# A change to a kernel

A Trainium2 kernel in raw Bass. Each change is traced through the code before it is run; then its result is given, and at the end why.

## The inputs

From the reference program:

~~~python
D_MODEL = 1024
BATCH = 1
SEQ = 512
DEPTH = 2
N_META = 16
BLOCK = 128
EPS = 1e-6
FOX_HEADS = 8
FOX_HEAD_DIM = 64
MLA_HEADS = 8
MLA_Q_RANK = 256
MLA_KV_RANK = 128
MLA_NOPE_DIM = 64
MLA_ROPE_DIM = 32
MLA_V_DIM = 64
ROPE_THETA = 10000.0
SWA_Q_HEADS = 8
SWA_KV_HEADS = 2
SWA_HEAD_DIM = 64
WINDOW = 128
N_BRANCH = 3
BRANCH_WIDTH = FOX_HEADS * FOX_HEAD_DIM
D_FF = 2816
CONV_WIDTH = 3
IN_SPLITS = (FOX_HEADS * FOX_HEAD_DIM, FOX_HEADS * FOX_HEAD_DIM, FOX_HEADS * FOX_HEAD_DIM, FOX_HEADS,
             MLA_Q_RANK, MLA_KV_RANK, MLA_ROPE_DIM,
             SWA_Q_HEADS * SWA_HEAD_DIM, SWA_KV_HEADS * SWA_HEAD_DIM, SWA_KV_HEADS * SWA_HEAD_DIM,
             N_BRANCH * D_MODEL)
IN_WIDTH = sum(IN_SPLITS)
kernel_name = 'hybrid_fox_mla_swa_convffn'
_drawn_inputs = setup_inputs
def setup_inputs(seed: int = 0) -> dict:
    key = jax.random.key(seed)
    ks = jax.random.split(key, 23)
    f32 = jnp.float32
    nrm = lambda k, shape, s: jax.random.normal(k, shape, f32) * s
    gain = lambda k, shape: 1.0 + 0.1 * jax.random.normal(k, shape, f32)
    return {
        'x': nrm(ks[0], (BATCH, SEQ, D_MODEL), 1.0),
        'meta_tokens': nrm(ks[1], (N_META, D_MODEL), 1.0),
        'norm1_g': gain(ks[2], (DEPTH, D_MODEL)),
        'w_in': nrm(ks[3], (DEPTH, D_MODEL, IN_WIDTH), D_MODEL ** -0.5),
        'fox_forget_b': 3.0 + 0.1 * jax.random.normal(ks[4], (DEPTH, FOX_HEADS), f32),
        'fox_q_g': gain(ks[5], (DEPTH, FOX_HEAD_DIM)),
        'fox_k_g': gain(ks[6], (DEPTH, FOX_HEAD_DIM)),
        'mla_q_a_g': gain(ks[7], (DEPTH, MLA_Q_RANK)),
        'mla_w_q_up': nrm(ks[8], (DEPTH, MLA_Q_RANK, MLA_HEADS * (MLA_NOPE_DIM + MLA_ROPE_DIM)), MLA_Q_RANK ** -0.5),
        'mla_kv_a_g': gain(ks[9], (DEPTH, MLA_KV_RANK)),
        'mla_w_kv_up': nrm(ks[10], (DEPTH, MLA_KV_RANK, MLA_HEADS * (MLA_NOPE_DIM + MLA_V_DIM)), MLA_KV_RANK ** -0.5),
        'mla_q_g': gain(ks[11], (DEPTH, MLA_NOPE_DIM + MLA_ROPE_DIM)),
        'mla_k_g': gain(ks[12], (DEPTH, MLA_NOPE_DIM + MLA_ROPE_DIM)),
        'swa_q_g': gain(ks[13], (DEPTH, SWA_HEAD_DIM)),
        'swa_k_g': gain(ks[14], (DEPTH, SWA_HEAD_DIM)),
        'swa_sinks': nrm(ks[15], (DEPTH, SWA_Q_HEADS), 0.5),
        'w_branch': nrm(ks[16], (DEPTH, N_BRANCH, BRANCH_WIDTH, D_MODEL), BRANCH_WIDTH ** -0.5),
        'w_o': nrm(ks[17], (DEPTH, D_MODEL, D_MODEL), D_MODEL ** -0.5),
        'norm2_g': gain(ks[18], (DEPTH, D_MODEL)),
        'ffn_w_up': nrm(ks[19], (DEPTH, D_MODEL, 2 * D_FF), D_MODEL ** -0.5),
        'ffn_conv_w': nrm(ks[20], (DEPTH, CONV_WIDTH, 2 * D_FF), CONV_WIDTH ** -0.5),
        'ffn_conv_b': nrm(ks[21], (DEPTH, 2 * D_FF), 0.02),
        'ffn_w_down': nrm(ks[22], (DEPTH, D_FF, D_MODEL), D_FF ** -0.5),
    }
def setup_inputs(seed=0):
    import zlib
    import numpy as np
    out = dict(_drawn_inputs(seed))
    spreads = {}
    factors = {'fox_forget_b': 31.056,
     'mla_q_a_g': 4.684,
     'mla_kv_a_g': 2.97,
     'mla_q_g': 4.521,
     'mla_k_g': 4.714,
     'swa_q_g': 2.956,
     'swa_k_g': 2.999,
     'swa_sinks': 26.602,
     'ffn_conv_b': 2.684,
     'fox_k_g': 3.095}
    for name, (base, spread) in spreads.items():
        noise = np.random.default_rng([zlib.crc32(name.encode()), seed]).standard_normal(out[name].shape)
        drawn = base * np.exp(spread * noise) if base else spread * noise
        out[name] = jnp.asarray(drawn.astype(out[name].dtype))
    for name, factor in factors.items():
        out[name] = (out[name] * factor).astype(out[name].dtype)
    return out
~~~

## The kernel

This version passes the check below. Parts that the changes do not touch are left out, as marked.

~~~python
import concourse.bass as bass
import numpy as np
from concourse import mybir
F32 = mybir.dt.float32
F32R = mybir.dt.float32r
ALU = mybir.AluOpType
ACT = mybir.ActivationFunctionType
P = 128
D = 1024
DEPTH = 2
SEQ = 512
META = 16
T = META + SEQ
TH = T // 2
TK = T + 2
KD = D // P
HEADS = 8
HD = 64
ROPE = 32
MQ = HD + ROPE
D_FF = 2816
FT = D_FF // P
EPS = 1e-6
NEG = -1.0e30
BIG = 3.0e38
PAIRS = HEADS // 2
MAX_PLACE = (None, 0, 2, 1)
FOX, MLA, SWA = range(3)
JOBS = [(FOX, p) for p in range(PAIRS)] + [(SWA, p) for p in range(PAIRS)] + [(MLA, p) for p in range(PAIRS)]
FIRST_JOB = {FOX: 0, SWA: PAIRS, MLA: 2 * PAIRS}
BLK = 8
CW = BLK * P
RAW, SPLIT = 2, 3
AHEAD = 2
OT_RING = 6
G_RING = 4
PT_RING = 3
ZERO_FIRST = [0 + n * 2 for n in range(10)]
ZERO_STEP = 2
OFF = np.cumsum([0, 512, 512, 512, 8, 256, 128, 32, 512, 128, 128])
O_FQ, O_FK, O_FV, O_FF, O_CQ, O_CKV, O_KR, O_SQ, O_SK, O_SV, O_GATE = (int(v) for v in OFF)
PC_N1, PC_N2 = 0, 8
PC_FQ, PC_FK, PC_QA, PC_KVA, PC_MQ, PC_MK, PC_SQ, PC_SK, PC_MKN = 16, 17, 18, 20, 21, 22, 23, 24, 25
GAINS = 26
PC_FB = 26
PC_SINK = 27
PC_SB = 35
PC_CW = 43
PC_CB = PC_CW + 3 * 2 * FT
PC_ALL = PC_CB + 2 * FT
WIDE = 528
SWM = META + 2 * P
CC_ID = 0
CC_ONE = CC_ID + P
CC_PAIR = CC_ONE + P
CC_GF = CC_PAIR + P
CC_ZERO = CC_GF + GAINS
CC_FIRST = CC_ZERO + 1
CC_CS = CC_FIRST
CC_WIDE = CC_CS + T
CC_SWM = CC_WIDE + WIDE
CC_BAND = CC_SWM + SWM
CC_TRI = CC_BAND + 1
CC_T0 = CC_BAND + 2 * P
CC_ALL = CC_T0 + SEQ
MEAN_OF = {"fq": HD, "fk": HD, "sq": HD, "sk": HD, "cq": 2 * P, "ckv": P, "mq": MQ, "mk": MQ}
NORMED = ("fq", "fk", "sq", "sk", "cq", "ckv", "mq", "mk")
BLOCKS = {"ff": KD, "fq": KD, "fk": KD, "fv": KD, "cq": KD, "ckv": KD, "sq": KD, "sk": KD, "sv": KD,
          "mq": 2, "mk": 1, "mv": 1, "g": KD, "y": PAIRS}
G_STORED_IN_H = {4: 0, 5: 1, 6: 4, 7: 5}
Y_LAST = [4, 5, 6, 7, 0, 1, 2, 3]
STAT_LAG = 2
NORM_LAG = 4
RS_LEAD = 17
BEGIN = [65, 94, 122, 161, 192, 222, 250, 282, 319, 354, 384, 429]
ORDER = 'fk0 gF0 fv0 fq1 fk1 gF1 fk2 fq2 fv1 fk3 fv2 fq3 gF2 sq0 sk gF3 fv3 gF4 sq1 sq2 sv gF6 gF5 yF0 gF7 cq0 cq1 yF1 sq3 yF2 yF3 ckv yF4 yF6 mq0 yF5 mv0 mq1 yF7 gS0 mk0 gS2 mv1 mq2 gS1 gS3 mq3 yS0 mk1 yS1 mq4 gS4 mv2 mq5 yS2 gS5 mk2 gS6 mq6 yS3 gS7 mq7 yS4 yS7 yS5 mk3 gM0 mv3 gM6 gM4 yS6 gM1 gM5 gM7 gM2 gM3'
M_LEAD = 25
M_STEP = 1.8
NT_LEAD = 4
ST_HEAD = 7
PV_LAG = 2
ST_END = 13
ZEROS = 10
ZERO_AT = 17
FIRST_STAT = 1
FIRST_LEAD = 16
FIRST_STEP = 0.8
START = [12, 16, 4, 18, 21, 26, 11]
LAG = {('dve', 'layer stat'): 1, ('dve', 'M'): 1, ('dve', 'MM'): 1, ('act', 'O'): -1, ('pool', 'high'): 2, ('act', 'head copy'): 1, ('act', 'tanh'): -1, ('dve', 'rope2'): 1, ('dve', 'decay'): 1, ('dve', 'rope'): 2, ('act', 'inverse'): 4, ('dve', 'heads'): 2, ('act', 'VT'): -1, ('dve', 'join'): 1, ('dve', 'VT'): 1, ('pe', 'MM'): 1, ('dve', 'turn'): 1}
LATE = {'sk': 2, 'cq': 2, 'fv': 1}
def constants():
    c = np.zeros((P, CC_ALL), np.float32)
    i = np.arange(P)[:, None]
    c[:, CC_ID:CC_ID + P] = np.eye(P)
    c[:, CC_ONE:CC_ONE + P] = 1.0
    c[:HD, CC_PAIR:CC_PAIR + HD] = 1.0
    c[HD:, CC_PAIR + HD:CC_PAIR + P] = 1.0
    half = ROPE // 2
    freqs = np.float32(10000.0) ** (-np.arange(half, dtype=np.float32) / np.float32(half))
    ang = (np.arange(T, dtype=np.float32)[:, None] * freqs[None, :]).T.astype(np.float32)
    cos, sin = np.cos(ang), np.sin(ang)
    c[:, CC_CS:CC_CS + T] = 1.0
    c[HD:MQ, CC_CS:CC_CS + T] = np.concatenate([cos, cos])
    c[MQ:P, CC_CS:CC_CS + T] = np.concatenate([-sin, sin])
    c[:, CC_WIDE + WIDE - P:CC_WIDE + WIDE] = np.where(np.arange(P)[None, :] <= i, 0.0, NEG)
    j = np.arange(2 * P)[None, :]
    c[:, CC_SWM + META:CC_SWM + SWM] = np.where((j > i) & (j <= i + P), 0.0, NEG)
    c[:, CC_BAND:CC_BAND + 2 * P] = np.where((j - 1 - i >= 0) & (j - 1 - i < P), 0.0, NEG)
    q = META + np.arange(SEQ)[None, :]
    dist = q - (i - 1)
    c[:, CC_T0:CC_ALL] = np.where((i <= META) | ((dist >= 0) & (dist < P)), 0.0, NEG)
    def factor(n, extra=1.0):
        return -extra / (2.0 * n)
    f = c[:, CC_GF:CC_GF + GAINS]
    f[:, PC_N1:PC_N1 + 2 * KD] = factor(D)
    f[:, PC_FQ] = f[:, PC_SQ] = factor(HD, HD ** -0.5)
    f[:, PC_FK] = f[:, PC_SK] = factor(HD)
    f[:, PC_QA:PC_QA + 2] = factor(2 * P)
    f[:, PC_KVA] = factor(P)
    f[:, PC_MQ] = factor(MQ, MQ ** -0.5)
    f[:, PC_MK] = f[:, PC_MKN] = factor(MQ)
    return c
def position_rows():
    out = np.zeros((1 + HEADS, 2, TK), np.float32)
    out[0, 0] = 1.0
    out[0, 1, 0:T] = np.arange(T)
    for h in range(HEADS):
        slope = 2.0 ** -(h + 1)
        out[1 + h, 0, 1:T + 1] = slope * np.arange(T)
        out[1 + h, 1, 1:T + 1] = -slope
    return out
class Signal:
    def __init__(self, nc, name, counts):
        self.sem = nc.alloc_semaphore(name)
        self.name, self.n = name, 0
        self.known = counts[name] if counts else None
        self.marks = {}
    def tick(self, key, by=1):
        self.n += by
        self.marks[key] = self.n
        return by
    def at(self, *key):
        return self.known[key] if self.known else 1
class Tile:
    def __init__(self, kind, m, i):
        self.kind, self.m, self.i = kind, m, i
        self.nk = BLOCKS[kind]
        self.slot = i % 2
        self.freed = None
        self.joint = None
        self.n = None
        self.raw = None
def mixer_plan():
    tiles, order, start, end = [], [], {}, {}
    def tile(kind, m=0):
        t = Tile(kind, m, len(tiles))
        tiles.append(t)
        return t
    def run(*ts):
        for t in ts:
            for k in range(t.nk):
                order.append((t, k))
# ... lines 163 to 166 left out
        kind, m = name.rstrip("0123456789"), int("0" + name.lstrip("abcdefghijklmnopqrstuvwxyzFSM"))
# ... lines 168 to 177 left out
        for before, after in zip(mine, mine[1:]):
# ... lines 179 to 181 left out
    def put(i, rank, *step):
        events.append((i, rank, len(events), step))
    def place(step):
        return step + ({"bank": None, "before": []},)
    raws = 0
    for t in tiles:
        if t.kind in NORMED:
# ... lines 189 to 191 left out
    for t in tiles:
        e = end[t.i]
        put(e, 0, "done", t)
        if t.kind in NORMED:
# ... lines 196 to 199 left out
                    continue
                t.joint = tiles[t.i - 1]
            late = LATE.get(t.kind, 0)
            put(min(e + STAT_LAG + late, next_in_slot[t.i] - 1), 3, "stat", t)
            if t.joint:
                put(e + 1, 3, "join", t)
            else:
                put(e + 1, 3, "split", t)
            at = e + NORM_LAG + late
            job = {"fq": 0, "fk": 0, "sq": PAIRS, "mk": 2 * PAIRS}.get(t.kind)
            job = t.m + job if job is not None else 2 * PAIRS + t.m // 2 if t.kind == "mq" else None
            if job is not None and job >= 2:
                at = max(at, BEGIN[job - 2] + ST_END)
# ... lines 213 to 223 left out
        if t.kind in ("fv", "sv", "mv"):
# ... lines 225 to 279 left out
    plan = {"tiles": tiles, "order": order}
# ... lines 281 to 284 left out
    turn, holder = 0, [None, None, None]
    for s in plan["pe"]:
        kind = s[0]
# ... lines 288 to 312 left out
        holder[turn] = takes
# ... lines 314 to 318 left out
        if t.kind in ("g", "y"):
# ... lines 320 to 331 left out
PLAN = weight_plan(mixer_plan()["order"])
CHUNKS = DEPTH * len(PLAN) // BLK
assert len(PLAN) % BLK == 0
def build(nc, W, H, PRM, CST, POS, OUT, SCR, counts):
    plan = mixer_plan()
    tiles, order = plan["tiles"], plan["order"]
    LB = len(PLAN)
    at = [(nc.sbuf_base + 63) // 64 * 64]
    def sb(name, shape, dt=F32, offset=None):
        size = int(np.prod(shape[1:])) * 4
        if offset is None:
            offset = at[0]
            at[0] += (size + 31) // 32 * 32
        return nc.alloc_sbuf_tensor_at(name, shape, dt, offset=offset)
# ... lines 346 to 381 left out
    at[0] = act_at
# ... lines 383 to 385 left out
    at[0] = mixer_end
    rawt = sb("rawt", [P, 3, T])
    sq_at = at[0]
    sq = sb("sq", [P, 2, T])
# ... lines 390 to 406 left out
    cst = sb("cst", [P, CC_ALL])
    exact = sb("exact", [P, 2, P], F32R, offset=cst_at + 4 * CC_ONE)
# ... lines 409 to 417 left out
    assert at[0] <= nc.sbuf_usable_end, (at[0], nc.sbuf_usable_end)
    ps = [nc.alloc_psum_tensor(f"ps{i}", [P, 1024], F32) for i in range(4)]
    banks = [ps[2][:, 0:512], ps[2][:, 512:1024], ps[3][:, 0:512]]
    heads_out = ps[3][:, 512:1024]
    ident = cst[:, CC_ID:CC_ID + P]
    ones = exact[:, 0, :].bitcast(F32)
    ones_r = exact[:, 0, :]
    pair_r = exact[:, 1, :]
    sq_hi = sqr[:, 0, :]
    sq_lo = sqr[:, 1, :]
    cs = cst[:, CC_CS:CC_CS + T]
    CENTRE = 512 - TH
    SLOTS = (2, 3, 0, 1)
    DN_SLOTS = (2, 3, 0, 1, 0, 1, 2, 3)
    def full(slot):
        return ps[slot][:, CENTRE:CENTRE + T]
    def last_bank(m):
        return ps[SLOTS[m // 2]][:, m % 2 * 512:m % 2 * 512 + SEQ]
    def half(slot, j):
        return ps[slot][:, CENTRE + j * TH:CENTRE + (j + 1) * TH]
    signals = []
    def S(name):
        s = Signal(nc, name, counts)
        signals.append(s)
        return s
    s_first = nc.alloc_semaphore("first_constants_loaded")
    s_cst = nc.alloc_semaphore("constants_loaded")
    s_prm = nc.alloc_semaphore("params_loaded")
    s_hin = [nc.alloc_semaphore(f"input_loaded{i}") for i in range(KD // 2)]
    s_out = nc.alloc_semaphore("output_stored")
    s_raw = [nc.alloc_semaphore(f"chunk_loaded{i}") for i in range(RAW)]
    s_hi = nc.alloc_semaphore("chunk_high_part")
    s_lo = nc.alloc_semaphore("chunk_split")
    s_start = nc.alloc_semaphore("chunk_started")
# ... lines 452 to 455 left out
    sum_ready = S("sum_squares_ready")
    high_ready = S("high_part_ready")
    low_ready = S("low_part_ready")
    copied = S("tile_copied")
    squared = S("tile_squared")
    squares_joined = S("latent_squares_joined")
    squares_rounded = S("latent_squares_rounded")
    squares_split = S("squares_split")
    stat_ready = S("statistic_ready")
    guess_ready = S("rsqrt_guess_ready")
    stat_copied = S("statistic_copied")
    layer_scale = S("layer_scale_ready")
    values_scaled = S("values_scaled")
    raw_taken = S("tile_scaled_down")
    query_turned = S("query_turned")
# ... lines 471 to 531 left out
    dve_step = S("dve_step")
    act_step = S("act_step")
    pool_step = S("pool_step")
    by_name = {"stat_copied": stat_copied, "values_ended": values_ended, "max_taken": max_taken, "shift_placed": shift_placed, "values_placed": values_placed,
               "meta_probs_ready": meta_probs_ready, "probs_ready": probs_ready,
               "meta_heads_copied": meta_heads_copied, "rope_summed": rope_summed}
    def frees(t):
        if t.kind == "ff":
            return rope_copied, ()
        if t.kind in NORMED:
            if t.kind == "cq" and t.m == 0:
                return copied, (t.i,)
            return (stat_copied if t.kind == "mq" else stat_taken), (t.i,)
        if t.kind in ("fv", "sv"):
            return values_scaled, (t.kind, t.m)
        if t.kind == "mv":
            return values_copied, (t.kind, t.m)
        if t.kind == "g":
            return gate_taken, t.m
        return gate_used, t.m
# ... lines 552 to 555 left out
    def value_set(br, p):
        return value_sets.index({FOX: f"fv{p}", SWA: f"sv{p // 2}", MLA: f"mv{p}"}[br])
    def last_job(v):
        return max(j for j, (br, p) in enumerate(JOBS) if value_set(br, p) == v)
    def ot_at(j):
        return j % OT_RING
    last_y = {t.m[0]: t.i for t in tiles if t.kind == "y"}
    stat_before, low_before, raw_before = {}, {}, {}
    prior, held, raws = None, {}, {}
    for t in tiles:
        if t.kind not in NORMED:
            continue
        places = [t.raw, (t.raw + 1) % 3] if t.kind == "mq" else [t.raw]
# ... lines 569 to 574 left out
        prior = t.i
# ... lines 576 to 580 left out
    def rows_of(br, e):
        if br == MLA:
            return slice(0, MQ), slice(0, MQ + 1)
        if e == 0:
            return slice(0, HD + 2), slice(0, MQ + 1)
        return slice(0, P), slice(0, P)
    def head_rows(br, e):
        return slice(0, MQ) if br == MLA else slice(e * HD, (e + 1) * HD)
    def key_tile(br, t):
        if br == SWA:
            n = P if t < 4 else META + 1
            q0 = META if t == 0 else P * t - 2
            return P * t, n, q0, min(T - q0, SEQ if t == 0 else 2 * P)
        n = P if t < 4 else META + 1
        q0 = max(META, P * t)
        return 1 + P * t, n, q0, T - q0
    ST_ITEMS = [(e, t) for e in range(2) for t in range(5)]
    def pt_slot(j, e, t):
        return (j * 10 + e * 5 + t) % PT_RING
    def pt_before(j, e, t):
        i = j * 10 + e * 5 + t - PT_RING
        return None if i < 0 else (i // 10, *ST_ITEMS[i % 10])
# ... lines 603 to 615 left out
    def gate_tile(m):
        br, d = m
        if br == FOX:
            return merged[:, d, :]
        if br == MLA and d in G_STORED_IN_H:
            return h[:, G_STORED_IN_H[d], :]
        i = d if br == SWA else KD + d
        return gsb[:, i % G_RING, :]
    def gate_before(m):
        br, d = m
        if br == FOX or (br == MLA and d in G_STORED_IN_H):
            return None
        i = (d if br == SWA else KD + d) - G_RING
        return (SWA, i) if 0 <= i < KD else None
    block = nc.Block()
    with block as blk:
        @blk.sync
        def _(sp):
            def load(n):
                if n >= CHUNKS:
                    return
                if n >= RAW:
                    sp.wait_ge(s_lo, n - RAW + 1)
                sp.dma_start(raw[:, n % RAW, :], W[n, :, :]).then_inc(s_raw[n % RAW], 16)
            def advance(l, i):
                n = l * LB + i
                if n % BLK == 0:
                    load(n // BLK + AHEAD + RAW)
# ... lines 644 to 696 left out
        def _(pool):
            began = {"last": None}
            def settled():
                if began["last"]:
                    sem, n = began["last"]
                    pool.wait_ge(sem, n)
            def chunk_low(c):
                if c >= CHUNKS:
                    return
                pool.wait_ge(s_hi, c + 1)
                settled()
                for a in range(0, CW, CW // 4):
                    part = slice(a, a + CW // 4)
                    ins = nc.gpsimd.tensor_tensor(wl[c % SPLIT][:, part], raw[:, c % RAW, part],
                                                  wh[c % SPLIT][:, part].bitcast(F32), ALU.subtract)
                ins.then_inc(s_lo, 1)
                began["last"] = (s_lo, c + 1)
            def advance(l, i):
                n = l * LB + i
                if n % BLK == 0:
                    chunk_low(n // BLK + AHEAD)
            def fill(t, lo, hi, i, e, c0, c1, value, by=1):
                settled()
                dst = t[lo:hi, i, e, c0:c1:by]
                ins = nc.gpsimd.tensor_copy(dst, unit[lo:hi, value:value + 1].broadcast_to([hi - lo, (c1 - c0 + by - 1) // by]))
                ins.then_inc(pool_step.sem, pool_step.tick(("fill", pool_step.n)))
                began["last"] = (pool_step.sem, pool_step.n)
# ... lines 724 to 728 left out
            def zero(i, n):
                t, lo, hi, e, c0, c1, value, by = fills[n]
                fill(t, lo, hi, i, e, c0, c1, value, by)
            nc.gpsimd.memset(unit[:, 0:1], 0.0)
            nc.gpsimd.memset(unit[:, 1:2], 1.0).then_inc(pool_step.sem, pool_step.tick(("unit",)))
            began["last"] = (pool_step.sem, pool_step.n)
# ... lines 735 to 740 left out
            for l in range(DEPTH):
                n_blocks = 0
                for s in plan["pool"]:
# ... lines 744 to 768 left out
                        began["last"] = (pool_step.sem, pool_step.n)
# ... lines 770 to 772 left out
                        began["last"] = (pool_step.sem, pool_step.n)
# ... lines 774 to 805 left out
                            began["last"] = (pool_step.sem, pool_step.n)
# ... lines 807 to 810 left out
                                began["last"] = (pool_step.sem, pool_step.n)
# ... lines 812 to 819 left out
                    elif s[0] == "high":
# ... lines 821 to 831 left out
                                began["last"] = (query_low.sem, query_low.n)
# ... lines 833 to 842 left out
                                began["last"] = (key_low.sem, key_low.n)
                        elif t.kind == "sk":
                            pool.wait_ge(key_high.sem, key_high.at(l, "sk"))
                            settled()
                            nc.gpsimd.tensor_tensor(skl[:, :], q32[:, t.n % 2, :], skh[:, :].bitcast(F32),
                                                    ALU.subtract).then_inc(key_low.sem, key_low.tick((l, "sk")))
                            began["last"] = (key_low.sem, key_low.n)
# ... lines 850 to 856 left out
                                began["last"] = (latent_ready.sem, latent_ready.n)
# ... lines 858 to 863 left out
                            began["last"] = (latent_ready.sem, latent_ready.n)
                        elif t.kind == "mq":
# ... lines 866 to 868 left out
                            nc.gpsimd.tensor_tensor(yq[0:MQ, j % 2, e, :], q32[0:MQ, t.n % 2, :],
                                                    xq[0:MQ, j % 2, e, :].bitcast(F32), ALU.subtract).then_inc(
                                query_low.sem, query_low.tick((l, j, e)))
                            began["last"] = (query_low.sem, query_low.n)
                        elif t.kind == "mk":
                            j = FIRST_JOB[MLA] + t.m
                            for e in range(2):
                                pool.wait_ge(key_high.sem, key_high.at(l, j, e))
                                settled()
                                nc.gpsimd.tensor_tensor(yk[0:MQ, j % 2, e, 1:T + 1], q32[0:MQ, e, :],
                                                        xk[0:MQ, j % 2, e, 1:T + 1].bitcast(F32),
                                                        ALU.subtract).then_inc(
                                    key_low.sem, key_low.tick((l, j, e)))
                                began["last"] = (key_low.sem, key_low.n)
                    elif s[0] == "head copy":
# ... lines 884 to 886 left out
                        nc.gpsimd.tensor_tensor(otl[:, ot_at(j), :], oraw[:, :], oth[:, ot_at(j), :].bitcast(F32),
                                                ALU.subtract).then_inc(heads_low.sem, heads_low.tick((l, j)))
                        began["last"] = (heads_low.sem, heads_low.n)
                for n_blocks in range(len(order), LB):
                    advance(l, n_blocks)
        @blk.scalar
        def _(act):
            def copy(out, in_):
                return nc.scalar.activation(out, in_, ACT.Copy)
            table = {"now": None}
            def logarithms():
                if table["now"] != "ln":
                    nc.scalar.preload_act_table_set("natural_log_exp_and_others")
                    table["now"] = "ln"
            def follows(ins):
                ins.then_inc(act_step.sem, act_step.tick(("a", act_step.n)))
                act.wait_ge(act_step.sem, act_step.n)
            def guess_root(n, bias):
                follows(nc.scalar.activation(square[:, :], ssum[:, :], ACT.Ln, scale=1.0 / n, bias=bias))
                follows(nc.scalar.activation(rstd[:, :], square[:, :], ACT.Exp, scale=-0.5))
                return nc.scalar.activation(square[:, :], rstd[:, :], ACT.Square)
            def rsqrt_guess(key, slot, n):
                act.wait_ge(stat_ready.sem, stat_ready.at(*key))
                copy(ssum[:, :], full(slot)).then_inc(stat_copied.sem, stat_copied.tick(key))
                act.wait_ge(stat_copied.sem, stat_copied.at(*key))
                return guess_root(n, epsb[:, 0:1])
            act.dma_start(prm[:, :, :], PRM[:, :, :]).then_inc(s_prm, 16)
            logarithms()
            def high_input(l, k):
                nc.scalar.activation(xh[:, k, :], h[:, k, :], ACT.Identity,
                                     scale=prm[:, l, PC_N1 + k:PC_N1 + k + 1]).then_inc(
                    high_ready.sem, high_ready.tick((l, "n1", k)))
            act.wait_ge(s_prm, 16)
            for k in range(KD):
                if k % 2 == 0:
                    act.wait_ge(s_hin[k // 2], 16)
                high_input(0, k)
                nc.scalar.activation(merged[:, k, :], h[:, k, :], ACT.Square).then_inc(
                    residual_squared.sem, residual_squared.tick((-1, "dn", k)))
            for l in range(DEPTH):
                for s in plan["act"]:
# ... lines 928 to 931 left out
                        act.wait_ge(ready_made.sem, ready_made.at())
                        rsqrt_guess((l, "n1"), 2, D).then_inc(guess_ready.sem, guess_ready.tick((l, "n1")))
                    elif s[0] == "done":
                        t = s[1]
                        if t.kind in NORMED:
                            act.wait_ge(tile_ready.sem, tile_ready.at(l, t.i))
                            if t.n >= 1 and not t.joint:
                                act.wait_ge(stat_ready.sem, stat_ready.at(l, "sq", t.n - 1))
                            rows = slice(0, MQ) if t.kind == "mq" else slice(0, P)
                            if t.kind != "mq":
                                for before in raw_before[t.i]:
                                    act.wait_ge(raw_taken.sem, raw_taken.at(l, before))
                                copy(rawt[:, t.raw, :], full(t.slot)).then_inc(copied.sem, copied.tick((l, t.i)))
                            if t.kind == "cq":
                                nc.scalar.activation(sq[:, 1 - t.m, :], full(t.slot),
                                                     ACT.Square).then_inc(squared.sem, squared.tick((l, t.i)))
                            else:
                                nc.scalar.activation(sq_hi[rows, :], full(t.slot)[rows, :], ACT.Square)
                                nc.scalar.activation(sq[rows, 1, :], full(t.slot)[rows, :],
                                                     ACT.Square).then_inc(squared.sem, squared.tick((l, t.i)))
                        elif t.kind == "ff":
                            act.wait_ge(tile_ready.sem, tile_ready.at(l, t.i))
                            if l > 0:
                                act.wait_ge(heads_low.sem, heads_low.at(l - 1, len(JOBS) - 1))
                            copy(oraw[0:HEADS, :], full(t.slot)[0:HEADS, :]).then_inc(
                                logit_taken.sem, logit_taken.tick((l,)))
                            copy(krt[HD:P, :], full(t.slot)[HD:P, :]).then_inc(
                                rope_copied.sem, rope_copied.tick((l,)))
                        elif t.kind == "mv":
                            act.wait_ge(tile_ready.sem, tile_ready.at(l, t.i))
                            n = value_sets.index(f"{t.kind}{t.m}")
                            if n > 0:
                                act.wait_ge(values_tail.sem, values_tail.at(l, n - 1))
                            copy(vt[:, 1:T + 1], full(t.slot)).then_inc(
                                values_copied.sem, values_copied.tick((l, t.kind, t.m)))
                    elif s[0] == "stat":
# ... lines 968 to 1034 left out
                            copy(skh[:, :], here).then_inc(key_high.sem, key_high.tick((l, "sk")))
# ... lines 1036 to 1059 left out
                        act.wait_ge(key_low.sem, key_low.at(l, "sk"))
# ... lines 1061 to 1171 left out
                def square_residual(which, k):
                    act.wait_ge(residual_updated.sem, residual_updated.at(l, which, k))
                    if k >= 2:
                        act.wait_ge(sum_ready.sem, sum_ready.at(l, which, k - 2))
                    nc.scalar.activation(hsq[:, k % 2, :], h[:, k, :], ACT.Square).then_inc(
                        residual_squared.sem, residual_squared.tick((l, which, k)))
# ... lines 1178 to 1211 left out
        def _(pe):
            def weights(n):
                c = n // BLK
                if n % BLK == 0:
                    pe.wait_ge(s_lo, c + 1)
                a = n % BLK * P
                return wh[c % SPLIT][:, a:a + P], wl[c % SPLIT][:, a:a + P]
            def gemm(n, slot, x_hi, x_lo, first, last, skip=0):
                a_hi, a_lo = weights(n)
                parts = [(half(slot, 0)[:, skip:TH], slice(skip, TH)), (half(slot, 1), slice(TH, T))]
                for j, (out, sl) in enumerate(parts):
                    a = nc.tensor.matmul(out, a_hi, x_hi[:, sl], start=first, stop=False)
                    if n % BLK == 0 and j == 0:
                        a.then_inc(s_start, 1)
                    nc.tensor.matmul(out, a_hi, x_lo[:, sl], start=False, stop=False)
                for out, sl in parts:
                    ins = nc.tensor.matmul(out, a_lo, x_hi[:, sl], start=False, stop=last)
                return ins
            def gemm_in_bank(n, out, x_hi, x_lo, first, last):
                a_hi, a_lo = weights(n)
                a = nc.tensor.matmul(out, a_hi, x_hi, start=first, stop=False)
                if n % BLK == 0:
                    a.then_inc(s_start, 1)
                nc.tensor.matmul(out, a_hi, x_lo, start=False, stop=False)
                return nc.tensor.matmul(out, a_lo, x_hi, start=False, stop=last)
            def stat(slot, rhs, lhs, first=True, last=True):
                for j in range(2):
                    ins = nc.tensor.matmul(half(slot, j), lhs, rhs[:, j * TH:(j + 1) * TH], start=first, stop=last)
                return ins
            def bank_free(l, place):
                for name, key in place["before"]:
                    pe.wait_ge(by_name[name].sem, by_name[name].at(l, *key))
            for l in range(DEPTH):
# ... lines 1245 to 1248 left out
                for s in plan["pe"]:
# ... lines 1250 to 1276 left out
                            ins.then_inc(tile_ready.sem, tile_ready.tick((l, t.i)))
                    elif s[0] == "layer stat":
                        if s[1] != (l == 0):
                            continue
                        if l == 0:
                            pe.wait_ge(s_first, 16)
                        pe.wait_ge(sum_ready.sem, sum_ready.at(l - 1, "dn", KD - 1))
                        stat(2, hsum[:, :], ones).then_inc(stat_ready.sem, stat_ready.tick((l, "n1")))
                    elif s[0] == "stat":
                        t = s[1]
                        pe.wait_ge(squares_split.sem, squares_split.at(l, t.i))
                        rows = slice(0, MQ) if t.kind == "mq" else slice(0, P)
                        if t.kind == "mq":
                            pe.wait_ge(query_turned.sem, query_turned.at(l, t.i))
                        lhs = ones_r if t.kind in ("cq", "mq", "ckv") else pair_r
                        stat(t.slot, sq_hi[rows, :], lhs[rows, :], last=False)
                        ins = stat(t.slot, sq_lo[rows, :], lhs[rows, :], first=False)
                        ins.then_inc(stat_ready.sem, stat_ready.tick((l, t.i)))
                        stat_ready.marks[(l, "sq", t.n)] = stat_ready.n
                        if t.kind == "cq":
                            stat_ready.marks[(l, "sq", t.n - 1)] = stat_ready.n
                    elif s[0] == "RS":
                        j, place = s[1], s[2]
# ... lines 1300 to 1511 left out
        def _(dve):
            def high_part(c):
                if c >= CHUNKS:
                    return
                dve.wait_ge(s_raw[c % RAW], 16 * (c // RAW + 1))
                if c >= SPLIT:
                    dve.wait_ge(s_start, c - SPLIT + 2)
                nc.vector.tensor_copy(wh[c % SPLIT][:, :], raw[:, c % RAW, :]).then_inc(s_hi, 1)
            def advance(l, i):
                n = l * LB + i
                if n % BLK == 0 and n > 0:
                    high_part(n // BLK + AHEAD)
            def step(ins, *key):
                ins.then_inc(dve_step.sem, dve_step.tick(key))
                dve.wait_ge(dve_step.sem, dve_step.at(*key))
            def newton(l, name, n, has_eps=False, out=rstd):
                dve.wait_ge(guess_ready.sem, guess_ready.at(l, name))
                if has_eps:
                    ins = nc.vector.tensor_tensor(square[:, :], ssum[:, :], square[:, :], ALU.mult)
                else:
                    ins = nc.vector.scalar_tensor_tensor(out=square[:, :], in0=ssum[:, :], scalar=n * EPS,
                                                         in1=square[:, :], op0=ALU.add, op1=ALU.mult)
                step(ins, l, "newton", name)
                nc.vector.scalar_tensor_tensor(out=out[:, :], in0=square[:, :], scalar=-3.0 * n, in1=rstd[:, :],
                                               op0=ALU.add, op1=ALU.mult).then_inc(
                    normed.sem, normed.tick((l, name)))
                dve.wait_ge(normed.sem, normed.at(l, name))
            def low_input(l, k):
                dve.wait_ge(high_ready.sem, high_ready.at(l, "n1", k))
                nc.vector.scalar_tensor_tensor(out=xl[:, k, :], in0=h[:, k, :], scalar=prm[:, l, PC_N1 + k:PC_N1 + k + 1],
                                               in1=xh[:, k, :].bitcast(F32), op0=ALU.mult, op1=ALU.subtract).then_inc(
                    low_ready.sem, low_ready.tick((l, "n1", k)))
            def low_of_merged(l, d):
                dve.wait_ge(merged_high.sem, merged_high.at(l, d))
                nc.vector.tensor_tensor(ml[:, d, :], merged[:, d, :], mh[:, d, :].bitcast(F32),
                                        ALU.subtract).then_inc(merged_low.sem, merged_low.tick((l, d)))
            def sum_square(l, which, k):
                dve.wait_ge(residual_squared.sem, residual_squared.at(l, which, k))
                squares = merged[:, k, :] if l < 0 else hsq[:, k % 2, :]
                if k == 0:
                    nc.vector.tensor_copy(hsum[:, :], squares).then_inc(
                        sum_ready.sem, sum_ready.tick((l, which, k)))
                else:
                    dve.wait_ge(sum_ready.sem, sum_ready.at(l, which, k - 1))
                    nc.vector.tensor_tensor(hsum[:, :], hsum[:, :], squares, ALU.add).then_inc(
                        sum_ready.sem, sum_ready.tick((l, which, k)))
            def low_parts_taken(l, t):
                for b, i in low_before[t.i]:
# ... lines 1560 to 1566 left out
                    elif b.kind == "sk":
                        dve.wait_ge(key_low.sem, key_low.at(l, "sk"))
                    elif b.kind in ("cq", "ckv"):
                        dve.wait_ge(latent_ready.sem, latent_ready.at(l, 2 if b.kind == "ckv" else i))
                    elif b.kind == "mq":
                        dve.wait_ge(query_low.sem, query_low.at(l, FIRST_JOB[MLA] + b.m // 2, b.m % 2))
                    else:
                        dve.wait_ge(key_low.sem, key_low.at(l, FIRST_JOB[MLA] + b.m, i))
            nc.vector.memset(epsb[:, :], EPS)
            nc.vector.memset(nmx[:, :, :], 0.0)
            nc.vector.memset(nm0[:, :], 0.0)
            nc.vector.memset(ptm[:, :, :], 0.0)
            dve.wait_ge(s_first, 16)
            nc.vector.tensor_copy(ones_r, cst[:, CC_ONE:CC_ONE + P])
            nc.vector.tensor_copy(pair_r, cst[:, CC_PAIR:CC_PAIR + P])
            dve.wait_ge(s_prm, 16)
            for k in range(KD):
                low_input(0, k)
                if k == 0:
                    high_part(0)
                    dve.wait_ge(s_hi, 1)
                    nc.vector.tensor_tensor(wl[0][:, :], raw[:, 0, :], wh[0][:, :].bitcast(F32), ALU.subtract).then_inc(
                        s_lo, 1)
                elif k == 3:
# ... lines 1591 to 1595 left out
            for k in range(KD - 4, KD):
                sum_square(-1, "dn", k)
            dve.wait_ge(s_first, 16)
            for l in range(DEPTH):
                nc.vector.tensor_tensor(gain[:, l, :], prm[:, l, 0:GAINS], cst[:, CC_GF:CC_GF + GAINS], ALU.mult)
                ins = nc.vector.tensor_scalar(nsink[:, l, :], prm[:, l, PC_SINK:PC_SINK + HEADS], -1.0, None, ALU.mult)
            ins.then_inc(ready_made.sem, ready_made.tick(()))
            dve.wait_ge(ready_made.sem, ready_made.at())
            for l in range(DEPTH):
                n_blocks = 0
                for s in plan["dve"]:
                    if s[0] == "block":
                        advance(l, n_blocks)
                        n_blocks += 1
                    elif s[0] == "layer stat":
                        if s[1] != (l == 0):
                            continue
                        newton(l, "n1", D, out=lrstd)
                        nc.vector.tensor_scalar(teps[:, :], ssum[:, :], EPS / D, EPS * EPS, ALU.mult, ALU.add).then_inc(
                            layer_scale.sem, layer_scale.tick((l,)))
                        dve.wait_ge(layer_scale.sem, layer_scale.at(l))
                    elif s[0] == "join":
                        t = s[1]
                        dve.wait_ge(squared.sem, squared.at(l, t.i))
                        nc.vector.tensor_tensor(sq[:, 1, :], sq[:, 0, :], sq[:, 1, :], ALU.add).then_inc(
                            squares_joined.sem, squares_joined.tick((l,)))
                        dve.wait_ge(squares_joined.sem, squares_joined.at(l))
                        nc.vector.tensor_copy(sq_hi[:, :], sq[:, 1, :]).then_inc(
                            squares_rounded.sem, squares_rounded.tick((l,)))
                        dve.wait_ge(squares_rounded.sem, squares_rounded.at(l))
                        nc.vector.tensor_tensor(sq_lo[:, :], sq[:, 1, :], sq_hi[:, :].bitcast(F32),
                                                ALU.subtract).then_inc(
                            squares_split.sem, squares_split.tick((l, t.i)))
                    elif s[0] == "split":
                        t = s[1]
                        rows = slice(0, MQ) if t.kind == "mq" else slice(0, P)
                        dve.wait_ge(squared.sem, squared.at(l, t.i))
                        nc.vector.tensor_tensor(sq_lo[rows, :], sq[rows, 1, :], sq_hi[rows, :].bitcast(F32),
                                                ALU.subtract).then_inc(
                            squares_split.sem, squares_split.tick((l, t.i)))
                    elif s[0] == "stat":
                        t = s[1]
                        if t.kind == "mk":
                            dve.wait_ge(stat_ready.sem, stat_ready.at(l, t.i))
                            dve.wait_ge(rope_summed.sem, rope_summed.at(l, 1))
                            dve.wait_ge(raw_taken.sem, raw_taken.at(l, stat_before[t.i]))
                            nc.vector.tensor_tensor(ssum[:, :], full(t.slot), rope_sum, ALU.add).then_inc(
                                stat_taken.sem, stat_taken.tick((l, t.i)))
                        elif t.kind != "mq":
                            dve.wait_ge(stat_ready.sem, stat_ready.at(l, t.i))
                            if stat_before[t.i] is not None:
                                dve.wait_ge(raw_taken.sem, raw_taken.at(l, stat_before[t.i]))
                            nc.vector.scalar_tensor_tensor(
                                out=ssum[:, :], in0=teps[:, :], scalar=float(MEAN_OF[t.kind]), in1=full(t.slot),
                                op0=ALU.mult, op1=ALU.add).then_inc(stat_taken.sem, stat_taken.tick((l, t.i)))
                    elif s[0] == "done":
                        t = s[1]
# ... lines 1653 to 1662 left out
                        elif t.kind == "g":
# ... lines 1664 to 1666 left out
                            elif t.m[0] != FOX:
# ... lines 1668 to 1670 left out
                                else:
                                    dve.wait_ge(gate_used.sem, gate_used.at(l, "sum", *before))
                            nc.vector.scalar_tensor_tensor(
                                out=gate_tile(t.m), in0=src, scalar=-0.5 / D, in1=lrstd[:, :],
                                op0=ALU.mult, op1=ALU.mult).then_inc(gate_taken.sem, gate_taken.tick((l,) + t.m))
                        elif t.kind == "mq":
                            dve.wait_ge(tile_ready.sem, tile_ready.at(l, t.i))
                            main, turned = rawt[:, t.raw, :], rawt[:, (t.raw + 1) % 3, :]
                            for before in raw_before[t.i]:
                                dve.wait_ge(raw_taken.sem, raw_taken.at(l, before))
                            nc.vector.tensor_tensor(turned[HD:MQ, :], src[MQ:P, :], gq[MQ:P, :], ALU.mult)
                            dve.wait_ge(squared.sem, squared.at(l, t.i))
                            nc.vector.tensor_tensor(main[0:MQ, :], src[0:MQ, :], gq[0:MQ, :], ALU.mult).then_inc(
                                query_turned.sem, query_turned.tick((l, t.i)))
                        elif t.kind == "y":
# ... lines 1686 to 1693 left out
                            if br != FOX:
                                nc.vector.tensor_tensor(merged[:, d, :], merged[:, d, :], gate, ALU.add).then_inc(
                                    gate_used.sem, gate_used.tick((l, "sum", br, d)))
                                dve.wait_ge(gate_used.sem, gate_used.at(l, "sum", br, d))
# ... lines 1698 to 1851 left out
                def residual(which, k, slot, scalar):
                    dve.wait_ge(tile_ready.sem, tile_ready.at(l, which, k))
                    nc.vector.scalar_tensor_tensor(out=h[:, k, :], in0=full(slot), scalar=scalar, in1=h[:, k, :],
                                                   op0=ALU.mult, op1=ALU.add).then_inc(
                        residual_updated.sem, residual_updated.tick((l, which, k)))
                def advance_by(n):
                    for _ in range(n):
                        advance(l, count["n"])
                        count["n"] += 1
# ... lines 1861 to 1914 left out
def pack_weights(inp):
# ... lines 1916 to 1920 left out
        at = {"fq": O_FQ, "fk": O_FK, "fv": O_FV, "cq": O_CQ, "ckv": O_CKV, "sq": O_SQ, "sk": O_SK, "sv": O_SV}
# ... lines 1922 to 1954 left out
    W = np.zeros((CHUNKS, P, CW), np.float32)
# ... lines 1956 to 1963 left out
    def cols(x, n):
        return x.reshape(n, P).T
# ... lines 1966 to 1987 left out
def kernel(**inputs):
# ... lines 1989 to 1999 left out
    def program(counts):
        nc = bacc.Bacc("TRN2", target_bir_lowering=False, num_devices=1, dynamic_dma_scratch_size=2048)
        args = [nc.dram_tensor(n, a.shape, F32, kind="ExternalInput").ap() for n, a in arrays.items()]
        args.append(nc.dram_tensor("out", (P, KD, SEQ), F32, kind="ExternalOutput").ap())
        args.append(nc.dram_tensor("residual", (P, KD, T), F32, kind="Internal").ap())
        return nc, build(nc, *args, counts)
# ... lines 2006 to 2012 left out
~~~

## The check

Each version is built for the chip and then run in the instruction-level simulator with its race detector on. The run must end, and the outputs must be finite and agree with the reference within bounds. A version can fail by a data race, a semaphore race, a deadlock, NaN or inf, wrong values, a read of memory that it has not written, or a refusal by the build. The simulator fills memory that was never written with NaN and refuses most reads of bytes that still belong to an earlier tile.

## Change 1, to the kernel above

~~~diff
--- before.py
+++ after.py
@@ -64,6 +64,7 @@
 CC_T0 = CC_BAND + 2 * P
 CC_ALL = CC_T0 + SEQ
 MEAN_OF = {"fq": HD, "fk": HD, "sq": HD, "sk": HD, "cq": 2 * P, "ckv": P, "mq": MQ, "mk": MQ}
+SPLIT_SQUARES = ('mk', 'sq')
 NORMED = ("fq", "fk", "sq", "sk", "cq", "ckv", "mq", "mk")
 BLOCKS = {"ff": KD, "fq": KD, "fk": KD, "fv": KD, "cq": KD, "ckv": KD, "sq": KD, "sk": KD, "sv": KD,
           "mq": 2, "mk": 1, "mv": 1, "g": KD, "y": PAIRS}
@@ -87,7 +88,7 @@
 FIRST_STEP = 0.8
 START = [12, 16, 4, 18, 21, 26, 11]
 LAG = {('dve', 'layer stat'): 1, ('dve', 'M'): 1, ('dve', 'MM'): 1, ('act', 'O'): -1, ('pool', 'high'): 2, ('act', 'head copy'): 1, ('act', 'tanh'): -1, ('dve', 'rope2'): 1, ('dve', 'decay'): 1, ('dve', 'rope'): 2, ('act', 'inverse'): 4, ('dve', 'heads'): 2, ('act', 'VT'): -1, ('dve', 'join'): 1, ('dve', 'VT'): 1, ('pe', 'MM'): 1, ('dve', 'turn'): 1}
-LATE = {'sk': 2, 'cq': 2, 'fv': 1}
+LATE = {'sk': 2, 'cq': 2, 'fv': 1, 'sq': 1}
 def constants():
     c = np.zeros((P, CC_ALL), np.float32)
     i = np.arange(P)[:, None]
@@ -203,7 +204,7 @@
             put(min(e + STAT_LAG + late, next_in_slot[t.i] - 1), 3, "stat", t)
             if t.joint:
                 put(e + 1, 3, "join", t)
-            else:
+            if t.kind in SPLIT_SQUARES:
                 put(e + 1, 3, "split", t)
             at = e + NORM_LAG + late
             job = {"fq": 0, "fk": 0, "sq": PAIRS, "mk": 2 * PAIRS}.get(t.kind)
@@ -421,6 +422,7 @@
     heads_out = ps[3][:, 512:1024]
     ident = cst[:, CC_ID:CC_ID + P]
     ones = exact[:, 0, :].bitcast(F32)
+    pair = exact[:, 1, :].bitcast(F32)
     ones_r = exact[:, 0, :]
     pair_r = exact[:, 1, :]
     sq_hi = sqr[:, 0, :]
@@ -459,7 +461,6 @@
     copied = S("tile_copied")
     squared = S("tile_squared")
     squares_joined = S("latent_squares_joined")
-    squares_rounded = S("latent_squares_rounded")
     squares_split = S("squares_split")
     stat_ready = S("statistic_ready")
     guess_ready = S("rsqrt_guess_ready")
@@ -535,6 +536,13 @@
     by_name = {"stat_copied": stat_copied, "values_ended": values_ended, "max_taken": max_taken, "shift_placed": shift_placed, "values_placed": values_placed,
                "meta_probs_ready": meta_probs_ready, "probs_ready": probs_ready,
                "meta_heads_copied": meta_heads_copied, "rope_summed": rope_summed}
+    square_before, holder = {}, [None, None]
+    for t in tiles:
+        if t.kind in NORMED:
+            places = (0, 1) if t.kind in SPLIT_SQUARES else (t.n % 2,)
+            square_before[t.i] = sorted({holder[p] for p in places if holder[p] is not None})
+            for p in places:
+                holder[p] = t.n
     def frees(t):
         if t.kind == "ff":
             return rope_copied, ()
@@ -935,20 +943,18 @@
                         t = s[1]
                         if t.kind in NORMED:
                             act.wait_ge(tile_ready.sem, tile_ready.at(l, t.i))
-                            if t.n >= 1 and not t.joint:
-                                act.wait_ge(stat_ready.sem, stat_ready.at(l, "sq", t.n - 1))
+                            for before in square_before[t.i]:
+                                act.wait_ge(stat_ready.sem, stat_ready.at(l, "sq", before))
                             rows = slice(0, MQ) if t.kind == "mq" else slice(0, P)
+                            if t.kind in SPLIT_SQUARES:
+                                nc.scalar.activation(sq_hi[rows, :], full(t.slot)[rows, :], ACT.Square)
+                            place = 1 if t.kind in SPLIT_SQUARES else t.n % 2
+                            nc.scalar.activation(sq[rows, place, :], full(t.slot)[rows, :],
+                                                 ACT.Square).then_inc(squared.sem, squared.tick((l, t.i)))
                             if t.kind != "mq":
                                 for before in raw_before[t.i]:
                                     act.wait_ge(raw_taken.sem, raw_taken.at(l, before))
                                 copy(rawt[:, t.raw, :], full(t.slot)).then_inc(copied.sem, copied.tick((l, t.i)))
-                            if t.kind == "cq":
-                                nc.scalar.activation(sq[:, 1 - t.m, :], full(t.slot),
-                                                     ACT.Square).then_inc(squared.sem, squared.tick((l, t.i)))
-                            else:
-                                nc.scalar.activation(sq_hi[rows, :], full(t.slot)[rows, :], ACT.Square)
-                                nc.scalar.activation(sq[rows, 1, :], full(t.slot)[rows, :],
-                                                     ACT.Square).then_inc(squared.sem, squared.tick((l, t.i)))
                         elif t.kind == "ff":
                             act.wait_ge(tile_ready.sem, tile_ready.at(l, t.i))
                             if l > 0:
@@ -1284,13 +1290,23 @@
                         stat(2, hsum[:, :], ones).then_inc(stat_ready.sem, stat_ready.tick((l, "n1")))
                     elif s[0] == "stat":
                         t = s[1]
-                        pe.wait_ge(squares_split.sem, squares_split.at(l, t.i))
                         rows = slice(0, MQ) if t.kind == "mq" else slice(0, P)
+                        single = t.kind in ("cq", "mq", "ckv")
+                        if t.kind in SPLIT_SQUARES:
+                            pe.wait_ge(squares_split.sem, squares_split.at(l, t.i))
+                        else:
+                            pe.wait_ge(squared.sem, squared.at(l, t.i))
+                        if t.kind == "cq":
+                            pe.wait_ge(squares_joined.sem, squares_joined.at(l))
                         if t.kind == "mq":
                             pe.wait_ge(query_turned.sem, query_turned.at(l, t.i))
-                        lhs = ones_r if t.kind in ("cq", "mq", "ckv") else pair_r
-                        stat(t.slot, sq_hi[rows, :], lhs[rows, :], last=False)
-                        ins = stat(t.slot, sq_lo[rows, :], lhs[rows, :], first=False)
+                        if t.kind in SPLIT_SQUARES:
+                            lhs = ones_r if single else pair_r
+                            stat(t.slot, sq_hi[rows, :], lhs[rows, :], last=False)
+                            ins = stat(t.slot, sq_lo[rows, :], lhs[rows, :], first=False)
+                        else:
+                            lhs = ones if single else pair
+                            ins = stat(t.slot, sq[rows, t.n % 2, :], lhs[rows, :])
                         ins.then_inc(stat_ready.sem, stat_ready.tick((l, t.i)))
                         stat_ready.marks[(l, "sq", t.n)] = stat_ready.n
                         if t.kind == "cq":
@@ -1576,9 +1592,6 @@
             nc.vector.memset(nmx[:, :, :], 0.0)
             nc.vector.memset(nm0[:, :], 0.0)
             nc.vector.memset(ptm[:, :, :], 0.0)
-            dve.wait_ge(s_first, 16)
-            nc.vector.tensor_copy(ones_r, cst[:, CC_ONE:CC_ONE + P])
-            nc.vector.tensor_copy(pair_r, cst[:, CC_PAIR:CC_PAIR + P])
             dve.wait_ge(s_prm, 16)
             for k in range(KD):
                 low_input(0, k)
@@ -1601,6 +1614,9 @@
                 ins = nc.vector.tensor_scalar(nsink[:, l, :], prm[:, l, PC_SINK:PC_SINK + HEADS], -1.0, None, ALU.mult)
             ins.then_inc(ready_made.sem, ready_made.tick(()))
             dve.wait_ge(ready_made.sem, ready_made.at())
+            dve.wait_ge(s_first, 16)
+            nc.vector.tensor_copy(ones_r, cst[:, CC_ONE:CC_ONE + P])
+            nc.vector.tensor_copy(pair_r, cst[:, CC_PAIR:CC_PAIR + P])
             for l in range(DEPTH):
                 n_blocks = 0
                 for s in plan["dve"]:
@@ -1617,15 +1633,8 @@
                     elif s[0] == "join":
                         t = s[1]
                         dve.wait_ge(squared.sem, squared.at(l, t.i))
-                        nc.vector.tensor_tensor(sq[:, 1, :], sq[:, 0, :], sq[:, 1, :], ALU.add).then_inc(
+                        nc.vector.tensor_tensor(sq[:, t.n % 2, :], sq[:, 0, :], sq[:, 1, :], ALU.add).then_inc(
                             squares_joined.sem, squares_joined.tick((l,)))
-                        dve.wait_ge(squares_joined.sem, squares_joined.at(l))
-                        nc.vector.tensor_copy(sq_hi[:, :], sq[:, 1, :]).then_inc(
-                            squares_rounded.sem, squares_rounded.tick((l,)))
-                        dve.wait_ge(squares_rounded.sem, squares_rounded.at(l))
-                        nc.vector.tensor_tensor(sq_lo[:, :], sq[:, 1, :], sq_hi[:, :].bitcast(F32),
-                                                ALU.subtract).then_inc(
-                            squares_split.sem, squares_split.tick((l, t.i)))
                     elif s[0] == "split":
                         t = s[1]
                         rows = slice(0, MQ) if t.kind == "mq" else slice(0, P)
~~~

### Trace

1. The diff, hunk by hunk.
- New `SPLIT_SQUARES = ('mk', 'sq')`.
- `LATE['sq'] = 1` moves the stat and norm events of `sq` tiles.
- `split` events are kept only for `mk` and `sq`.
- `pair` is an F32 view of `exact[:, 1, :]`.
- The `squares_rounded` semaphore is dropped.
- `square_before` and `holder` list the earlier users of each half of `sq`.
- ACT "done": the squares move ahead of the copy into `rawt`, and non-split kinds write `sq[:, t.n % 2]`.
- PE "stat": non-split kinds wait on `squared` and run an F32 matmul from `sq`.
- The DVE copies into `ones_r` and `pair_r` move from the prologue to after `ready_made`.
- DVE "join" shrinks to one add.

2. Names and signals. `squares_rounded` was used only in the "join" block, and that block drops it. `squares_split` is still ticked by "split" for `mk` and `sq`, and PE waits on it only for those kinds. `squares_joined` is ticked once a layer by `cq1`. `MEAN_OF` is unchanged. No counter is left without a producer.

3. Does the two-place `sq` ring hold? Tiles of `NORMED` run fk0, fq1, fk1, fk2, ... Taking `t.n` as their running number, n = 0, 1, 2, 3 use places 0, 1, 0, 1. n = 2 waits on the stat of n = 0 through `square_before`. A split tile takes both places, so its `square_before` holds both last users. It leaves itself as both holders, and the next two tiles both wait on it, unless the first of them is split too. For the middle trip, cq0 = a and cq1 = a + 1 take different halves. The add writes `sq[:, (a+1) % 2]` and reads both. The tile a + 2 waits on mark `("sq", a)`, which PE sets with the cq statistic (`stat_ready.marks[(l, "sq", t.n - 1)]`). The joined sum is therefore consumed before a + 2 overwrites its half. The ring closes.

4. Operands. `sq` is F32 in SBUF and `pair`/`ones` are F32 views, so both sides of the new matmul have one dtype. Each output is a `half` of 264 columns, or 1056 bytes: `CENTRE` = 512 - 264 = 248, so half 0 spans 248..511 and half 1 spans 512..775. Each stays in one bank. `first=True, last=True` opens and closes the group. For mq, rows 0..95 are used on both operands and written by the square. These are legal. There is no new allocation.

5. Who now stands between the ACT copy and PE's statistic? The statistic writes `half(t.slot, 0)` and `half(t.slot, 1)`, the same columns as `full(t.slot)`. The tile's own value is there until ACT has read it. Old ACT order: `copy(rawt[:, t.raw, :], full(t.slot))` first, then the squares with the `squared` tick. PE waited on `squares_split`, which followed `squared`, and the copy was issued before that tick on ACT's strict FIFO.

New ACT order for fk0 (slot `t.i % 2`, n = 0):
- wait `tile_ready`;
- `activation(sq[rows, place, :], full(t.slot)[rows, :], ACT.Square).then_inc(squared.sem, ...)`;
- wait `raw_taken` for each of `raw_before`;
- `copy(rawt[:, t.raw, :], full(t.slot)).then_inc(copied.sem, ...)`.

PE's stat for fk0 waits on `squared.at(l, t.i)` and then issues `stat(t.slot, sq[rows, t.n % 2, :], lhs[rows, :])`. `squared` is met when the square completes, with the copy still to start or under way.

6. Does another wait close it? The PE stat branch is printed whole: `squares_split` or `squared`, then `squares_joined` for cq and `query_turned` for mq. None is `copied`. `bank_free` is not called in this branch. PE's earlier waits concern earlier tiles. The following PE blocks do work in the other slot and take weights through `s_lo`, which comes from GpSimd and DVE, not from ACT's copy. STAT_LAG of 2 blocks sets program position only and is not a dependency. For split kinds the path is `squared` to DVE "split" to `squares_split`, again without `copied`. mq is safe: it has no ACT copy, and `query_turned` covers the DVE reads. cq0's slot is guarded by `frees` returning `copied`. Its partner cq1 has its own copy after its square, and the join waits only on `squared`. So fk, fq, sq, cq1, ckv and mk all leave a PSUM read by ACT and a PSUM write by PE unordered. The Trainium skill's PSUM page says two engines on one bank and quadrant must be guarded by a semaphore, so this is also a bank conflict.

7. Could the delayed copy instead form a cycle? It waits on `raw_taken` of earlier tiles, and those waits existed before, only earlier in the same ACT step. PE now waits on less, not more. No cycle shows.

8. The moved constant copies. `exact` sits at `cst_at + 4 * CC_ONE`, so `ones` names the bytes of `cst[:, CC_ONE:]`. In the old prologue `ones_r` was written before `sum_square(-1, "dn", k)`. PE's first statistic waits for `s_first` and `sum_ready.at(-1, "dn", 7)`, then runs `stat(2, hsum[:, :], ones)`. That `sum_ready` value covered the copy. Now DVE writes `ones_r` after its wait on `ready_made`, later than `sum_ready`, and nothing printed on the PE path waits for it. DVE does not wait for `guess_ready` until after the copies. The PE read of `ones` and the DVE write of `ones_r` are unordered. Lines 1245 to 1248 of PE are left out and may hold a wait, so this one rests partly on unseen lines. The bytes hold 1.0 either way, so the value survives, but the accesses still race.

9. The same move for `pair`: fk0's stat on PE waits only on ACT's `squared`, no longer on DVE's `squares_split`. Its `pair` read comes around block 10. The DVE path through `s_hi` reaches PE after the copies only when chunk 3 is needed (block 24), because the loop's first `high_part` is `high_part(1 + AHEAD)`. This is a further unordered pair unless an omitted line covers it.

10. Values if no race were charged: F32 squares against exact ones give a statistic at least as precise as the split form. The join's simple sum is right, since PE reads place `t.n % 2` for cq1. No NaN source shows, since every `sq` row read is written first.

11. Weighing. The missing order between the ACT copy out of `full(t.slot)` and PE's overwrite is present in fully printed lines and recurs for most normed tiles in each layer. The `ones_r` rewrite against PE's layer statistic would be met even earlier. Both are of one kind: a data race is the forecast, with wrong values only a secondary consequence.

Verdict before the run: it fails with a data race (chance of passing: 4 in 100).

### Result

The version failed with a data race.

~~~text
RaceCondition: Single-core race (core 0)
WRITE(exact_97) without proper synchronization with prior op READ(exact_97) which is PE instruction #98, but this WRITE is only synchronized with PE instructions through #0.
Prior Instruction I-6388 :  PE Matmult out=[dt.float32@ps2_set+512:[[1024, 128], [1, 264]]] in=[dt.float32@hsum_91_set+264:[[528, 128], [1, 264]], dt.float32@exact_97_set:[[256, 128], [1, 128]]] start_tensor_calc=True stop_tensor_calc=True tile_size=(128, 128) tile_position=(0, 0)  update:S[statistic_ready]++1
Current Instruction I-22527 : DVE TensorCopy wait:S[first_constants_loaded]>=16 out=[dt.float32r@exact_97_set:[[256, 128], [1, 128]]] in=[dt.float32@cst_96_set+128:[[2507, 128], [1, 128]]] 
~~~

## Trying a fix

Step 8 found it: PE #98 reads `exact_97` in the layer statistic, and DVE I-22527 rewrites it unordered. The copies must precede DVE's last `sum_ready` tick, which also covers step 9. Steps 5 and 6 stand: PE's statistic needs a wait on `copied`.

~~~diff
--- before.py
+++ after.py
@@ -1299,4 +1299,6 @@
                         if t.kind == "cq":
                             pe.wait_ge(squares_joined.sem, squares_joined.at(l))
+                        if t.kind != "mq":
+                            pe.wait_ge(copied.sem, copied.at(l, t.i))
                         if t.kind == "mq":
                             pe.wait_ge(query_turned.sem, query_turned.at(l, t.i))
@@ -1607,4 +1609,7 @@
                 if k >= 4:
                     sum_square(-1, "dn", k - 4)
+            dve.wait_ge(s_first, 16)
+            nc.vector.tensor_copy(ones_r, cst[:, CC_ONE:CC_ONE + P])
+            nc.vector.tensor_copy(pair_r, cst[:, CC_PAIR:CC_PAIR + P])
             for k in range(KD - 4, KD):
                 sum_square(-1, "dn", k)
@@ -1615,7 +1620,4 @@
             ins.then_inc(ready_made.sem, ready_made.tick(()))
             dve.wait_ge(ready_made.sem, ready_made.at())
-            dve.wait_ge(s_first, 16)
-            nc.vector.tensor_copy(ones_r, cst[:, CC_ONE:CC_ONE + P])
-            nc.vector.tensor_copy(pair_r, cst[:, CC_PAIR:CC_PAIR + P])
             for l in range(DEPTH):
                 n_blocks = 0
~~~

PE's wait for `sum_ready.at(-1, "dn", KD - 1)` now covers both constant copies, and `copied` orders ACT's PSUM read before the statistic. That copy waited for `raw_taken` ahead of `squared` in the old order too, so no new cycle is expected. The remaining risk is that left-out lines place other data over the first half of `sq`, or that the later `sq` events upset the plan. Both seem less likely than a pass. Chance of passing: 82 in 100.

The patched version passed the check.

The run confirms that constant copies placed ahead of the last `sum_square` calls are ordered before PE's reads; it was not run on a chip. Both changes are real orders, so the fault is cured, at the price of part of the copies' move. "Must precede" is too strong: a semaphore ticked by the copies, with a PE wait, would do. That step 9 is covered rests on left-out plan lines. No run tested the `copied` wait alone.

## Why change 1 failed

The rule is that one engine's read and another's write of the same bytes need a semaphore order, whichever view names the bytes. It comes from the message and from the Trainium skill's architecture page, by which the engines run in parallel and synchronize only through semaphores.

Before the change the constant copies preceded `sum_square(-1, "dn", k)` in DVE's program, so PE's `sum_ready` wait covered them.

On a chip this pair would probably do no harm: `constants()` puts 1.0 in those bytes before `s_first`, and the copy rewrites 1.0. That is not run.

The trace in hindsight. Step 8 decided it, and step 11 rightly expected this pair to be met before the PSUM one. The message settles step 8's doubt: no omitted PE line ordered the pair.

Step 6's list "fk, fq, sq, cq1, ckv and mk" leaves out sk, which has the same gap. The PSUM fault was not reported by the run of change 1; the patched version closes it with `pe.wait_ge(copied.sem, copied.at(l, t.i))`. Unrepaired, that order could damage `rawt` on a chip (not run).

Steps 3, 5 and 9 rest partly on left-out lines. `ORDER` names neither ff nor fq0, so fk0 as n = 0 and a `pair` read "around block 10" are guesses. Whether step 9's pair raced in the failing version is unsettled. The patched version orders it if PE's first layer statistic comes before fk0's, which is likely.

To carry over. When an initialising write moves later in an engine's program, find every reader of its bytes under any view name and check that some semaphore value it waits for is still ticked only once the write is complete. When a tick moves ahead of another read by the same engine, check who overwrites what that read takes.
